# A change to a kernel

A Trainium2 kernel in raw Bass. Each change is traced through the code before it is run; then its result is given, and at the end why.

## The inputs

From the reference program:

~~~python
D_MODEL = 1024
BATCH = 1
SEQ = 512
DEPTH = 2
N_MIXERS = 2
N_A = (DEPTH + 1) // 2
N_B = DEPTH // 2
MLA_HEADS = 16
MLA_Q_RANK = 512
MLA_KV_RANK = 256
MLA_NOPE = 64
MLA_ROPE = 32
MLA_V = 64
MLA_IN = MLA_Q_RANK + MLA_KV_RANK + MLA_ROPE
DSA_HEADS = 16
DSA_KV_HEADS = 4
DSA_GROUP = DSA_HEADS // DSA_KV_HEADS
DSA_HEAD_DIM = 64
IDX_HEADS = 8
IDX_DIM = 64
TOPK_MAX = 256
DSA_IN = (DSA_HEADS * DSA_HEAD_DIM + 2 * DSA_KV_HEADS * DSA_HEAD_DIM
          + IDX_HEADS * IDX_DIM + IDX_DIM + IDX_HEADS)
MEM_LEN = 256
XA_HEADS = 4
XA_HEAD_DIM = D_MODEL // XA_HEADS
FFN_HIDDEN = -(-8 * D_MODEL // (3 * 256)) * 256
REL_BUCKETS = 32
REL_MAX_DIST = 128
Q_BLOCK = 128
ROPE_BASE = 10000.0
LN_EPS = 1e-5
RMS_EPS = 1e-6
ALPHA = (2 * DEPTH) ** 0.25
BETA = (8 * DEPTH) ** -0.25
gather_rows = jax.vmap(lambda table, idx: table[idx])
DEPTH_2 = 1
ATTN_W = D_MODEL // 2
N_ATTN_HEADS = 8
HEAD_DIM = ATTN_W // N_ATTN_HEADS
POOL_W = D_MODEL - ATTN_W
D_FF = 2816
CONV_W = 3
def setup_inputs(seed=0):
    out = dict(first_inputs(seed))
    for name, value in second_inputs(seed + 1).items():
        if name != "x":
            out[name + "_2"] = value
    return out
def setup_inputs(seed=0):
    import zlib
    import numpy as np
    out = dict(_drawn_inputs(seed))
    spreads = {}
    factors = {'mla_q_norm': 8.0,
     'mla_kv_norm': 8.0,
     'norm1_g_2': 8.0,
     'norm2_g_2': 8.0,
     'pool_scale_2': 3.237,
     'ffn_conv_b_2': 8.0,
     'final_g_2': 2.878}
    for name, (base, spread) in spreads.items():
        noise = np.random.default_rng([zlib.crc32(name.encode()), seed]).standard_normal(out[name].shape)
        drawn = base * np.exp(spread * noise) if base else spread * noise
        out[name] = __import__('jax').numpy.asarray(drawn.astype(out[name].dtype))
    for name, factor in factors.items():
        out[name] = (out[name] * factor).astype(out[name].dtype)
    return out
~~~

## The kernel

This version passes the check below. Parts that the changes do not touch are left out, as marked.

~~~python
from contextlib import ExitStack
import numpy as np
import concourse.bass as bass
from concourse import mybir
ALU = mybir.AluOpType
ACT = mybir.ActivationFunctionType
F32 = mybir.dt.float32
F32R = mybir.dt.float32r
BF16 = mybir.dt.bfloat16
I32 = mybir.dt.int32
P = 128
S, D, MEM = 512, 1024, 256
# ... lines 13 to 28 left out
UW = 2048
STAGES = [
    ("x_in", 0, 8), ("mla_in", 4, 7), ("mla_ukv", 2, 16), ("mla_uq", 4, 12), ("mla_o", 4, 8),
    ("xa_kv0", 8, 16), ("xa_q0", 4, 8), ("xa_o0", 4, 8),
    ("ffn_in0", 22, 44), ("ffn_down0", 11, 0),
    ("dsa_qi", 2, 4), ("dsa_ki", 1, 3), ("dsa_q", 4, 8), ("dsa_k", 1, 2), ("dsa_v", 1, 4), ("dsa_k2", 0, 4), ("dsa_o", 4, 8),
    ("xa_kv1", 8, 16), ("xa_q1", 4, 8), ("xa_o1", 4, 8),
    ("ffn_in1", 22, 44), ("ffn_down1", 11, 0),
    ("fox_u", 2, 4), ("fox_f", 1, 1), ("fox_qk", 4, 8), ("fox_v", 2, 8), ("fox_pool", 1, 4), ("fox_o", 4, 8),
    ("ffn_in2", 22, 44), ("ffn_down2", 11, 0),
]
UNIT0, TILE0, UNITS, TILES = {}, {}, {}, {}
_u, _t = 0, 4
for _name, _nu, _nt in STAGES:
    UNIT0[_name], TILE0[_name], UNITS[_name], TILES[_name] = _u, _t, _nu, _nt
    _u, _t = _u + _nu, _t + _nt
N_UNITS = _u
LOADS = {"mla_uq": 8, "mla_ukv": 4}
LOADED = []
for _name, _nu, _ in STAGES:
    for _ in range(_nu):
        LOADED.append((LOADED[-2] if len(LOADED) > 1 else 0) + 16 * LOADS.get(_name, 2))
STEP0 = {"mla": 4, "xa0": 68, "dsa": 84, "xa1": 148, "fox": 164}
# ... lines 52 to 115 left out
def build_program(nc, A, consts, out):
    ctx = ExitStack()
    with ctx:
# ... lines 119 to 125 left out
        def at(name, shape, offset, dt=F32):
# ... lines 127 to 132 left out
        RAW = keep("RAW", [P, 2, UW])
        WH = keep("WH", [P, 2, UW], F32R)
        WL = keep("WL", [P, 2, UW], F32R)
# ... lines 136 to 254 left out
        w_loaded = [sem("w_loaded0"), sem("w_loaded1")]
        slot_cleared = sem("slot_cleared")
        w_hi = sem("w_hi")
        w_split = sem("w_split")
        tile_ready = sem("tile_ready")
# ... lines 260 to 308 left out
        keys_padded = sem("keys_padded")
# ... lines 310 to 363 left out
        half_split = sem("half_split")
# ... lines 365 to 379 left out
        KV_CHUNKS = {3: (0, 1), 4: (2, 3), 5: (4, 5), 6: (6,), 7: (7,)}
        MOD_S = 11
        BOFF = [0, 128, 384, 768]
        AXX = mybir.AxisListType.X
        PBUF = {"mla": PB_M, "xa0": PB_X, "xa1": PB_X, "dsa": PB_D, "fox": PB_F}
        PTB = {"mla": PT_M, "xa0": PT_X, "xa1": PT_X, "dsa": PT_D, "fox": PT_F}
        def logits_bank(name, i):
            return bank[i // 2 % 2][:, MEM * (i % 2):] if name[:2] == "xa" else bank[i % 4][:, :]
        def turned_bank(name, i):
            return bank[(2 if name[:2] == "xa" else 4) + i % 2]
        def head_rows(hh):
            return slice(64 * (hh % 2), 64 * (hh % 2) + 64)
        EVEN0 = {"mla_o": 1, "fox_o": 1 + HEADS // 2}
        W_HALF = [slice(0, UW // 2), slice(UW // 2, UW)]
# ... lines 394 to 399 stand in the diff
            return ap.bitcast(F32)
        def chunks(w, rows=P):
            return w.rearrange("(c p) n -> p c n", p=rows)
        def wide(w, c0):
            wv = chunks(w)
            def unit(i, raw):
                r = raw.rearrange("p (c n) -> p c n", n=256)
                cols = bass.ds(i * 256 + c0, 256)
                return [(r[:, 0:4], wv[:, 0:4, cols]), (r[:, 4:8], wv[:, 4:8, cols])]
            return unit
        def narrow(w, c0, n):
            wv = chunks(w)
            def unit(i, raw):
                r = raw[:, 0:DC * n].rearrange("p (c n) -> p c n", n=n)
# ... lines 414 to 452 left out
        SOURCES = {
            "mla_uq": uq, "mla_ukv": ukv, "mla_o": wide(A["mla_w_o"][0], 0),
# ... lines 455 to 457 left out
            "fox_u": wide(fox_w, 1544), "fox_pool": pool_w, "fox_o": wide(A["w_out_2"][0], 0),
            "ffn_in2": gated(A["ffn_up_2"][0]), "ffn_down2": rows(A["ffn_down_2"][0]),
        }
        for layer in range(DEPTH):
            SOURCES[f"xa_kv{layer}"] = wide(A["xa_w_kv"][layer], 0)
            SOURCES[f"xa_q{layer}"] = wide(A["xa_w_q"][layer], 0)
# ... lines 464 to 467 left out
        def _(sp):
# ... lines 469 to 477 left out
            def load(name, i, j):
                u0 = UNIT0[name]
                slot = (u0 + j) % 2
                src = SOURCES[name] if name in SOURCES else None
                if not (isinstance(i, int) and u0 + i < 2):
                    sp.wait_ge(w_split, i + (u0 - 1))
                parts = src(i, RAW[:, slot, :])
                for dst, part in parts:
                    sp.dma_start(dst, part).then_inc(w_loaded[slot], 16)
            def mla_staging():
                half = slice(NOPE, NOPE + ROPE)
                sp.wait_ge(c_split, 6)
                sp.wait_ge(tile_free, TILE0["mla_uq"] + 3)
# ... lines 491 to 493 left out
                def group(g, first):
                    for hh in range(4):
                        lo = NOPE * (hh % 2)
                        if not first:
                            sp.wait_ge(logits_ready, g * 16 + (STEP0["mla"] - 16 + 4 * hh + 4))
# ... lines 499 to 502 left out
                        if hh % 2:
                            if not first:
                                sp.wait_ge(av_done, g * 16 + (STEP0["mla"] - 16 + 4 * hh + 4))
# ... lines 506 to 557 left out
        def by_pairs(eng, nu, body):
            if nu > 2:
                with eng.Fori(0, nu // 2) as pair:
                    for j in range(2):
                        body(pair * 2 + j, j)
            else:
                for i in range(nu // 2 * 2):
                    body(i, i)
            if nu % 2:
                body(nu - 1, 0)
        def split_hi(act, u, par, wait):
            act.wait_ge(w_loaded[par], wait[2])
            if wait[0] is not None:
                act.wait_ge(wait[0], wait[1])
            nc.scalar.activation(WH[:, par, :], RAW[:, par, :], ACT.Copy).then_inc(w_hi, 1)
        def split_lo(dve, u, par):
            dve.wait_ge(w_hi, u + 1)
            nc.vector.tensor_tensor(WL[:, par, :], RAW[:, par, :], f32(WH[:, par, :]),
                                    ALU.subtract).then_inc(w_split, 1)
        def next_hi(act, name, i, j, used, count):
            u = UNIT0[name] + 2
            if isinstance(i, int) and u + i >= N_UNITS:
                return
            par = (UNIT0[name] + j) % 2
            loads = LOADED[u + i] if isinstance(i, int) else (i - j) * 16 + LOADED[u + j]
            split_hi(act, u + i, par, (used, count, loads))
        def next_lo(dve, name, i, j):
            u = UNIT0[name] + 2
            if isinstance(i, int) and u + i >= N_UNITS:
                return
            split_lo(dve, u + i, (UNIT0[name] + j) % 2)
        @block.tensor
        def _(pe):
# ... lines 591 to 609 left out
            def wcols(slot, n, k0, k1, nch=DC):
                return [(WH[:, slot, c * n + k0:c * n + k1], WL[:, slot, c * n + k0:c * n + k1]) for c in range(nch)]
            def xpairs(hi=XH, lo=XL, nch=DC, c0=0):
                return [(hi[:, c0 + c, :], lo[:, c0 + c, :]) for c in range(nch)]
            def wait_unit(name, i):
                pe.wait_ge(w_split, i + (UNIT0[name] + 1))
            def wide_stage(name, xs, fill=None, order=range(DC), behind=None, halves=False, amid=None):
                def first():
                    wait_unit(name, 0)
                    slot = UNIT0[name] % 2
# ... lines 620 to 629 left out
                def unit(i, j):
                    wait_unit(name, i)
                    slot = (UNIT0[name] + j) % 2
# ... lines 633 to 638 left out
                if halves:
                    in_halves(name, xs, fill, amid)
                    by_pairs(pe, UNITS[name] - 2, lambda i, j: unit(i + 2, j))
                elif fill is None:
                    by_pairs(pe, UNITS[name], unit)
                else:
# ... lines 645 to 648 left out
                    by_pairs(pe, UNITS[name] - 2, lambda i, j: unit(i + 2, j))
# ... lines 650 to 678 left out
            def in_halves(name, xs, fill, amid=None):
                t = TILE0[name]
                slots = [(UNIT0[name] + u) % 2 for u in range(2)]
# ... lines 682 to 750 left out
            def attention(name, groups, heads, logits, av, o_free, staged):
                steps = 4 * heads
                s0 = STEP0[name]
                xa = name[:2] == "xa"
                def do_logits(g, i):
                    staged("qk", g, i)
                    pe.wait_ge(max_done, g * steps + (s0 + (i // 2 * 2 - 2 if xa else i - 3)))
                    logits(g, i, logits_bank(name, i)).then_inc(logits_ready, 1)
                def do_turn(g, i):
# ... lines 760 to 762 left out
                    for kb in range(2 if xa else i % 4 + 1):
# ... lines 764 to 771 left out
                def tick(at):
                    ahead = (at(4),)
                    if xa:
# ... lines 775 to 800 left out
            slot = UNIT0["mla_in"] % 2
            wait_unit("mla_in", 0)
            for c in range(DC):
                pe.wait_ge(x_split, FILL0["x0"] + max(c, 1) + 1)
                for k in range(2):
                    w = slice(256 * c + P * k, 256 * c + P * k + P)
                    ops = [(a[:, slot, w], b[:, c, :]) for a, b in ((WH, XH), (WH, XL), (WL, XH))]
# ... lines 808 to 815 left out
            def down_tiles(i, first, n):
                wait_unit("mla_in", i)
                for k in range(n):
                    t = t0 + first + k
                    tile_start(t)
                    w = wcols((UNIT0["mla_in"] + i) % 2, P * n, P * k, P * k + P)
# ... lines 822 to 827 left out
            def up_keys_values(i):
                wait_unit("mla_ukv", i)
                slot = (UNIT0["mla_ukv"] + i) % 2
# ... lines 831 to 840 left out
            def rotate_queries(r):
                pe.wait_ge(tile_free, TILE0["mla_uq"] + 3 * (r - 1) + 1)
# ... lines 843 to 858 left out
            for i in range(4):
                wait_unit("mla_uq", i)
                slot = (UNIT0["mla_uq"] + i) % 2
                for n, k in enumerate((2, 0, 1)):
                    t = TILE0["mla_uq"] + 3 * i + n
# ... lines 864 to 890 left out
            attention("mla", 4, 4, mla_logits, head_av("mla", pair_of_heads(V_M)), o_split("mla_o", FILL0["mla_o"]),
                      mla_staged)
            wide_stage("mla_o", xpairs(), "mla_o", behind=memory_turn(0))
            def cross_attention(layer, stage):
# ... lines 895 to 897 left out
                def unit(first):
                    def one(i, j):
                        v = i + first
                        wait_unit(name, v)
                        slot = (UNIT0[name] + j) % 2
# ... lines 903 to 920 left out
                by_pairs(pe, 4, unit(4))
                wide_stage(f"xa_q{layer}", xpairs(), f"ln{3 * layer}")
# ... lines 923 to 937 left out
                def o_free(pe, g, i):
                    if i in (8, 12):
                        pe.wait_ge(x_split, FILL0[f"xa{layer}_o"] + i // 2 - 2)
                attention(f"xa{layer}", 1, 4, logits, av, o_free, not_staged)
                wide_stage(f"xa_o{layer}", xpairs(), f"xa{layer}_o")
                half_norm(f"ln{3 * layer + 1}", (tile_free, TILE0[f"xa_o{layer}"] + DC))
            def down_stage(f):
                name = f"ffn_down{f}"
                def unit(i, j, first, last):
                    wait_unit(name, i)
                    pe.wait_ge(hid_split, i * 2 + (FC * f + 2))
                    slot = (UNIT0[name] + j) % 2
                    for n in (6, 7, 0, 1, 2, 3, 4, 5) if first else range(DC):
# ... lines 951 to 953 left out
                        for c in range(2):
                            x = i * 2 + c
                            w = [h[:, slot, D * c + P * n:D * c + P * n + P] for h in (WH, WL)]
# ... lines 957 to 984 left out
            slot = UNIT0["dsa_ki"] % 2
# ... lines 986 to 1008 left out
            for i in range(4):
                wait_unit("dsa_q", i)
                slot = (UNIT0["dsa_q"] + i) % 2
# ... lines 1012 to 1029 left out
            slot = UNIT0["dsa_k"] % 2
# ... lines 1031 to 1035 left out
            row_tiles(TILE0["dsa_v"], wcols(UNIT0["dsa_v"] % 2, 256, 0, 256), 256)
# ... lines 1037 to 1078 left out
            pe.wait_ge(keys_padded, 2)
# ... lines 1080 to 1087 left out
            slot = UNIT0["fox_f"] % 2
# ... lines 1089 to 1092 left out
            for i in range(2):
                wait_unit("fox_v", i)
                row_tiles(TILE0["fox_v"] + 4 * i, wcols((UNIT0["fox_v"] + i) % 2, 256, 0, 256), 256)
            wait_unit("fox_pool", 0)
            slot = UNIT0["fox_pool"] % 2
            for g in range(4):
                t = TILE0["fox_pool"] + g
                tile_start(t)
                pe.wait_ge(pool_split, g + 1)
                three(bank[t % 4][:, :], [(WH[:, slot, P * g:P * g + P], WL[:, slot, P * g:P * g + P])],
# ... lines 1103 to 1106 left out
            pe.wait_ge(keys_padded, 4)
# ... lines 1108 to 1114 left out
            attention("fox", 1, 8, fox_logits, head_av("fox", pair_of_heads(VF)), o_split("fox_o", FILL0["fox_o"] + 4),
# ... lines 1116 to 1143 left out
        def _(act):
# ... lines 1145 to 1150 left out
            split_hi(act, 0, 0, (None, 0, LOADED[0]))
# ... lines 1152 to 1155 left out
            split_hi(act, 1, 1, (None, 0, LOADED[1]))
            def after_unit(name, i, j, tiles_through):
                next_hi(act, name, i, j, tile_ready, tiles_through)
            t0 = TILE0["mla_in"]
            def down_out(i, first, dsts):
# ... lines 1161 to 1163 left out
                after_unit("mla_in", i, i, t0 + first + len(dsts))
# ... lines 1165 to 1197 left out
            deviation(1, KVRANK, 2)
            gains((4, 5), 1, 2)
            down_out(3, 5, (CR[:, 2, :], CR[:, 3, :]))
            squares((0, 1, 2, 3), 3)
            up_out(0, range(8))
            after_unit("mla_ukv", 0, 0, TILE0["mla_ukv"] + 8)
            deviation(0, QRANK, 7)
            up_out(1, range(4))
            gains((0, 1, 2, 3), 4, 10)
            up_out(1, range(4, 8))
            after_unit("mla_ukv", 1, 1, TILE0["mla_ukv"] + 16)
            for i in range(4):
                for n, k in enumerate((2, 0, 1)):
                    t = TILE0["mla_uq"] + 3 * i + n
# ... lines 1212 to 1218 stand in the diff
                xa = name[:2] == "xa"
                def exps(g, i):
                    w = MEM if xa else P * (i % 4) + P
                    if scale is None:
                        act.wait_ge(max_done, g * steps + (s0 + i + 1))
                    else:
                        act.wait_ge(negmax_done, g * steps + (s0 + i + 1))
                    low, by = (MX, -1.0) if scale is None else (NM, scale)
                    pb = PBUF[name][:, i % 4, 0:w]
                    nc.scalar.activation(pb, pb, ACT.Exp, bias=low[:, i % 4:i % 4 + 1], scale=by,
                                         accum_out=RS[:, i % 4:i % 4 + 1]).then_inc(exp_done, 1)
                def evac(g, i):
                    w = MEM if xa else P * (i % 4) + P
                    act.wait_ge(turned, g * steps + (s0 + i + 1))
                    act.wait_ge(av_done, g * steps + (s0 + i - 1))
                    copy(PTB[name][:, i % 2, 0:w], turned_bank(name, i)[:, 0:w]).then_inc(pt_done, 1)
                def outs(g, i):
                    if xa:
# ... lines 1237 to 1239 left out
                                out_tile(0, i // 4 * 2 + d)
                    elif i % 4 == 3:
                        act.wait_ge(av_done, g * steps + (s0 + i + 1))
                        out_tile(g, i // 4)
                def tick(at):
                    for op, step in ((exps, at(0)), (evac, at(-2)), (after, at(-3)), (outs, at(-3 if xa else -4))):
                        if step is not None and op is not None:
                            op(*step)
                pipeline(act, groups, steps, 3 if xa else 4, 0, tick)
            def o_hi(g, k):
                copy(XH[:, k, :], bank[4 + k % 4][:, :]).then_inc(x_hi, 1)
            def head_hi(g, hh):
                r = head_rows(hh)
# ... lines 1253 to 1258 stand in the diff
                    after_unit(name, i, j, i * 2 + (TILE0[name] + 2))
                by_pairs(act, UNITS[name], unit)
            def nothing(i, j):
                pass
            def proj_and_memory(stage, layer):
                for i in range(4):
                    if i == 2:
                        for n in range(4):
                            act.wait_ge(m_turned, 4 * layer + n + 1)
                            copy(MH[:, 2 * n:2 * n + 2, :],
                                 bank[4 + n][:, :].rearrange("p (c m) -> p c m", m=MEM)).then_inc(m_hi, 1)
                    after_unit(stage, i, i, TILE0[stage] + 2 * i + 2)
            def norm(name, ready, var_bank, g_col, b_col, out_to_x, hi, src, then=None, later=False, before=None, amid=None):
# ... lines 1272 to 1347 left out
            def cross_attention(layer, stage):
                proj_and_memory(stage, layer)
                name = f"xa_kv{layer}"
                def kv(first):
                    def unit(i, j):
# ... lines 1353 to 1361 left out
                        after_unit(name, v, j, v * 2 + (TILE0[name] + 2))
                    return unit
                def first_unit():
                    act.wait_ge(tile_free, TILE0[name])
                    kv(0)(0, 0)
                def next_units():
                    kv(0)(1, 1)
                    kv(0)(2, 0)
                shift = ln(3 * layer, bank[7], later=True, amid=(first_unit, next_units))
                for v in range(3, 8):
                    first = v // 4 * 4
                    kv(first)(v - first, v % 2)
                    for c in KV_CHUNKS[v]:
                        shift(c)
                q = f"xa_q{layer}"
                def queries(i, j):
# ... lines 1378 to 1385 stand in the diff
                    after_unit(f"xa_o{layer}", i, i, TILE0[f"xa_o{layer}"] + 2 * i + 2)
                half_ln(f"ln{3 * layer + 1}")
            def hidden(f):
                name = f"ffn_in{f}"
                def unit(i, j):
                    if f < DEPTH and not (isinstance(i, int) and i == 1):
                        mod_load(i + (MOD_N * f + 2))
                    b0, b1 = bank[(TILE0[name] + 2 * j) % 4], bank[(TILE0[name] + 2 * j + 1) % 4]
                    t = i * 2 + TILE0[name]
                    early = isinstance(i, int) and i < 2
                    if early:
                        after_unit(name, i, j, t + 2)
                        if f < DEPTH and i == 1:
                            mod_load(i + (MOD_N * f + 2))
# ... lines 1400 to 1412 left out
                    if f < 2 and not early:
                        after_unit(name, i, j, t + 2)
                    act.wait_ge(tile_free, t + 2)
                    copy(HH[:, bass.ds(i, 1), :], HF[:, j, :]).then_inc(hid_hi, 1)
                    if f == 2 and not early:
                        after_unit(name, i, j, t + 2)
                for i in range(2):
                    unit(i, i)
                by_pairs(act, FC - 2, lambda i, j: unit(i + 2, j))
# ... lines 1422 to 1433 left out
            for i in range(2):
                after_unit("dsa_qi", i, i, TILE0["dsa_qi"] + 2 * i + 2)
# ... lines 1436 to 1447 left out
            after_unit("dsa_ki", 0, 0, t + 3)
            for i in range(4):
# ... lines 1450 to 1459 left out
                after_unit("dsa_q", i, i, TILE0["dsa_q"] + 2 * i + 2)
# ... lines 1461 to 1464 left out
            after_unit("dsa_k", 0, 0, TILE0["dsa_k"] + 2)
# ... lines 1466 to 1511 left out
            after_unit("dsa_v", 0, 0, TILE0["dsa_v"] + 4)
# ... lines 1513 to 1530 left out
            for i in range(2):
                after_unit("fox_u", i, i, TILE0["fox_u"] + 2 * i + 2)
# ... lines 1533 to 1546 left out
            after_unit("fox_f", 0, 0, t + 1)
            for i in range(4):
# ... lines 1549 to 1556 left out
                after_unit("fox_qk", i, i, TILE0["fox_qk"] + 2 * i + 2)
                act.wait_ge(pool_dve, POOL_DONE[i])
                copy(PLH[:, i, :], PW[:, 0, :]).then_inc(pool_hi, 1)
            for i in range(2):
                for k in range(NQ):
                    t = TILE0["fox_v"] + 4 * i + k
                    act.wait_ge(tile_ready, t + 1)
                    copy(VF[:, k, 256 * i:256 * i + 256], bank[t % 4][:, 0:256]).then_inc(tile_free, 1)
                after_unit("fox_v", i, i, TILE0["fox_v"] + 4 * i + 4)
            for g in range(4):
                t = TILE0["fox_pool"] + g
                act.wait_ge(tile_ready, t + 1)
                sc = COLS["pool_scale"] + g
                nc.scalar.activation(UF[:, g, :], bank[t % 4][:, :], ACT.Copy, scale=COL[:, sc:sc + 1]).then_inc(tile_free, 1)
# ... lines 1571 to 1578 stand in the diff
            for i in range(4):
                gate_square(2 * i)
                if i < 3:
                    after_unit("fox_o", i, i, TILE0["fox_o"] + 2 * i + 2)
                    gate_square(2 * i + 1)
            for h in range(2):
                if h == 0:
                    act.wait_ge(half_in, 5)
                else:
                    act.wait_ge(tile_free, TILE0["fox_o"] + DC)
                nc.scalar.activation(half_square(DC - 1, h), XT[:, DC - 1, HALF[h]], ACT.Square).then_inc(gate_squared, 1)
            for h in range(2):
                half_deviation("rms2", h)
                half_shift("rms2", h)
# ... lines 1593 to 1616 left out
        def _(dve):
# ... lines 1618 to 1625 left out
            for c in range(DC):
                dve.wait_ge(x_upper, c + 1)
                nc.vector.tensor_tensor(XL[:, c, :], bank[c][:, :], f32(XH[:, c, :]), ALU.subtract).then_inc(x_split, 1)
# ... lines 1629 to 1645 left out
            for k in range(2):
# ... lines 1647 to 1655 left out
                if k == 0:
                    next_lo(dve, "mla_in", 0, 0)
# ... lines 1658 to 1672 left out
            def rank_lows(cs, count):
                for n, c in enumerate(cs):
                    dve.wait_ge(c_affine, count + 2 * n + 2)
                    nc.vector.tensor_tensor(CL[:, c, :], CR[:, c, :], f32(CH[:, c, :]), ALU.subtract).then_inc(c_split, 1)
# ... lines 1677 to 1680 left out
                nc.vector.tensor_tensor(RP[:, 1, :], bank[4 + r % 2][:, :], SIN[:, :], ALU.mult).then_inc(rope_dve, 1)
                dve.wait_ge(rope_dve, 3 * r + 2)
                nc.vector.tensor_tensor(KR[:, :] if r == 0 else x, RP[:, 0, :], RP[:, 1, :], ALU.add).then_inc(rope_dve, 1)
                dve.wait_ge(rope_dve, 3 * r + 3)
            for i in range(1, 3):
                next_lo(dve, "mla_in", i, i)
            normalise_rank(1, (4, 5), 0)
            rank_lows((4, 5), 2)
            next_lo(dve, "mla_in", 3, 3)
            dve.wait_ge(trig_act, 1)
            rope(0)
            next_lo(dve, "mla_ukv", 0, 0)
            normalise_rank(0, (0, 1, 2, 3), 3)
            rank_lows((0, 1, 2, 3), 10)
# ... lines 1695 to 1701 stand in the diff
                s0 = STEP0[name]
                xa = name[:2] == "xa"
                def maxima(g, i):
                    w = MEM if xa else P * (i % 4) + P
                    pb = PBUF[name][:, i % 4, 0:w]
                    dve.wait_ge(turned, g * steps + (s0 + i - 3))
                    in1 = bias(g, i)
                    dve.wait_ge(logits_ready, g * steps + (s0 + (i // 2 * 2 + 2 if xa else i + 1)))
                    dve.sem_inc(logits_seen, 1)
                    negated = name != "mla"
                    nc.vector.tensor_tensor_reduce(pb, logits_bank(name, i)[:, 0:w], in1, -scale if negated else 1.0,
                                                   -TAKEN if negated else TAKEN, ALU.add, ALU.min if negated else ALU.max,
                                                   MX[:, i % 4:i % 4 + 1]).then_inc(max_done, 1)
                def negate(g, i):
                    if name != "mla":
# ... lines 1717 to 1723 left out
                def normalise(g, i):
                    w = MEM if xa else P * (i % 4) + P
# ... lines 1726 to 1728 left out
                def outs(g, i):
                    if out_tile is None:
                        return
                    if xa:
# ... lines 1733 to 1737 left out
                def tick(at):
                    for op, step in ((before, at(0)), (invert, at(0)), (normalise, at(0)), (maxima, at(LAG)), (negate, at(LAG)),
                                     (outs, at(-4 if xa else -5))):
# ... lines 1741 to 1745 left out
                pipeline(dve, groups, steps, 4 if xa else 5, LAG, tick)
            dve.wait_ge(x_kept, DC)
            def o_lo(fill, hi0):
                def out_tile(g, k):
                    dve.wait_ge(x_hi, hi0 + k + 1)
                    nc.vector.tensor_tensor(XL[:, k, :], bank[4 + k % 4][:, :], f32(XH[:, k, :]),
                                            ALU.subtract).then_inc(x_split, 1)
                return out_tile
            def head_lo(fill, hi0):
                def out_tile(g, hh):
                    r, pair = head_rows(hh), bass.ds(g * 2 + hh // 2, 1)
                    if hh % 2:
                        dve.wait_ge(x_hi, g * 2 + (hi0 + hh // 2 + 1))
                    else:
                        dve.wait_ge(even_hi, g * 2 + (EVEN0[fill] + hh // 2))
                    nc.vector.tensor_tensor(XL[r, pair, :], bank[6 + hh % 2][r, :], f32(XH[r, pair, :]),
                                            ALU.subtract).then_inc(x_split if hh % 2 else even_split, 1)
                return out_tile
# ... lines 1764 to 1769 stand in the diff
                        t = i * 2 + (TILE0[stage] + k)
                        b = bank[(TILE0[stage] + 2 * j + k) % 4]
                        c = bass.ds(i * 2 + k, 1)
                        dve.wait_ge(tile_ready, t + 1)
                        if stage in ("xa_o0", "xa_o1", "fox_o") and (i, k) == (3, 1):
                            for h, cols in enumerate(HALF):
                                last = DC - 1
                                if gain is None:
                                    ins = nc.vector.scalar_tensor_tensor(
                                        out=ZB[:, last, cols], in0=XT[:, last, cols], scalar=ALPHA, in1=b[:, cols],
                                        op0=ALU.mult, op1=ALU.add)
                                else:
                                    ins = nc.vector.scalar_tensor_tensor(
# ... lines 1783 to 1792 left out
                    if split_last or not (isinstance(i, int) and i == 3):
                        next_lo(dve, stage, i, j)
# ... lines 1795 to 1798 left out
            def norm(name, src, mean_bank, ready, last_lo=None):
                k = NORM_I[name]
                if mean_bank is not None:
                    dve.wait_ge(mean_ready, k + 1)
                    for c in range(DC):
                        dve.wait_ge(*ready(c))
                        nc.vector.tensor_tensor(ZB[:, c, :], ZB[:, c, :], mean_bank[:, :], ALU.subtract).then_inc(centred, 1)
# ... lines 1806 to 1809 left out
            def half_centre(name, ready, h):
                dve.wait_ge(half_mean, CENTRED[name, h] + 1)
                for c in range(DC):
                    dve.wait_ge(*ready(c))
                    z = ZB[:, c, HALF[h]]
                    nc.vector.tensor_tensor(z, z, bank[4 + 2 * h][:, HALF[h]], ALU.subtract).then_inc(half_centred, 1)
            def shared_lo(name):
                u, cols = SHARED[name], W_HALF[0]
                dve.wait_ge(w_hi, u + 1)
                dve.wait_ge(w_part, SHARED_N[name])
                nc.vector.tensor_tensor(WL[:, u % 2, cols], RAW[:, u % 2, cols], f32(WH[:, u % 2, cols]),
                                        ALU.subtract).then_inc(w_split, 1)
# ... lines 1822 to 1824 left out
            def half_low(name, h, src, c):
                dve.wait_ge(half_hi, 8 * SPLIT[name, h] + c + 1)
                nc.vector.tensor_tensor(XL[:, c, HALF[h]], src[:, c, HALF[h]], f32(XH[:, c, HALF[h]]),
                                        ALU.subtract).then_inc(half_split, 1)
# ... lines 1829 to 1846 left out
            def low(fill, src, c):
                dve.wait_ge(x_hi, c + (x_hi0(fill) + 1))
                tile = bass.ds(c, 1)
                nc.vector.tensor_tensor(XL[:, tile, :], src[:, tile, :], f32(XH[:, tile, :]),
                                        ALU.subtract).then_inc(x_split, 1)
# ... lines 1852 to 1875 left out
                nc.vector.tensor_reduce(MODP[:, bass.ds(n, 1), :], ACCT[:, :].rearrange("p (b r) -> p b r", r=32),
                                        AXX, ALU.add).then_inc(mod_step, 1)
            def cross_attention(layer, stage):
                def memory_lows(i):
                    for n in range(4) if i == 2 else ():
                        dve.wait_ge(m_hi, 4 * layer + n + 1)
                        nc.vector.tensor_tensor(ML[:, 2 * n:2 * n + 2, :],
                                                bank[4 + n][:, :].rearrange("p (c m) -> p c m", m=MEM),
                                                f32(MH[:, 2 * n:2 * n + 2, :]), ALU.subtract).then_inc(m_split, 1)
                def first_lows():
                    for v in range(3):
                        next_lo(dve, f"xa_kv{layer}", v, v % 2)
                ln_proj(3 * layer, stage, memory_lows, first_lows)
                for v in range(3, 8):
# ... lines 1890 to 1898 stand in the diff
                half_ln(f"ln{3 * layer + 1}", lambda c: (tile_free, TILE0[o] + c + 1))
            def mod_columns(f):
                m = slice(MOD_N * f, MOD_N * f + MOD_N)
                b = COLS["mod_b"]
                dve.wait_ge(mod_mm, f + 1)
                nc.vector.tensor_tensor(MODC[:, m], bank[5][:, S // 2:S // 2 + MOD_N], COL[:, b + MOD_N * f:b + MOD_N * f + MOD_N],
                                        ALU.add).then_inc(mod_out, 1)
            def hidden(f):
                name = f"ffn_in{f}"
                def unit(i, j):
                    b0, b1 = bank[(TILE0[name] + 2 * j) % 4], bank[(TILE0[name] + 2 * j + 1) % 4]
                    t = i * 2 + TILE0[name]
                    early = isinstance(i, int) and i < 2
                    if early:
                        next_lo(dve, name, i, j)
# ... lines 1914 to 1931 left out
                    if f < 2 and not early:
                        next_lo(dve, name, i, j)
                    dve.wait_ge(hid_hi, i + (FC * f + 1))
                    nc.vector.tensor_tensor(HL[:, bass.ds(i, 1), :], HF[:, j, :], f32(HH[:, bass.ds(i, 1), :]),
                                            ALU.subtract).then_inc(hid_split, 1)
                    if f == 2 and not early:
                        next_lo(dve, name, i, j)
# ... lines 1939 to 1942 left out
                by_pairs(dve, FC - 2, lambda i, j: unit(i + 2, j))
                down = f"ffn_down{f}"
                next_lo(dve, down, 0, 0)
                with dve.Fori(0, 4) as pair:
                    for j in range(2):
                        next_lo(dve, down, pair * 2 + (1 + j), 1 + j)
                opening = UNIT0[down] + 11
                for c in range(DC):
# ... lines 1951 to 1956 left out
                    elif f < 2:
                        nc.vector.scalar_tensor_tensor(out=ZB[:, c, :], in0=XT[:, c, :], scalar=ALPHA, in1=bank[c][:, :],
                                                       op0=ALU.mult, op1=ALU.add).then_inc(y_free, 1)
                        if c < 4:
                            cols = slice(UW // 4 * c, UW // 4 * c + UW // 4)
                            dve.wait_ge(w_hi, opening + 1)
                            ins = nc.vector.tensor_tensor(WL[:, opening % 2, cols], RAW[:, opening % 2, cols],
                                                          f32(WH[:, opening % 2, cols]), ALU.subtract)
                            if c == 3:
                                ins.then_inc(w_split, 1)
# ... lines 1967 to 1977 left out
            for i in range(2):
                next_lo(dve, "dsa_qi", i, i)
            next_lo(dve, "dsa_ki", 0, 0)
# ... lines 1981 to 2018 left out
            nc.vector.tensor_scalar(PQ[:, :], PK[:, :], KC[:, K_THR:K_THR + 1], None, ALU.subtract).then_inc(offsets_done, 1)
# ... lines 2020 to 2052 left out
            for h in range(2):
                nc.vector.memset(K_D[64 - 64 * h:128 - 64 * h, h, :], 0.0).then_inc(keys_padded, 1)
# ... lines 2055 to 2057 left out
            dve.wait_ge(w_split, UNIT0["dsa_v"] + 2)
            next_lo(dve, "dsa_v", 0, 0)
# ... lines 2060 to 2084 left out
            for i in range(2):
                next_lo(dve, "fox_u", i, i)
            next_lo(dve, "fox_f", 0, 0)
            dve.wait_ge(tile_free, TILE0["fox_f"] + 1)
            dve.wait_ge(f_act, 3)
            nc.vector.scalar_tensor_tensor(out=FG[:, 2, :], in0=FG[:, 0, :], scalar=0.0, in1=FG[:, 1, :],
                                           op0=ALU.min, op1=ALU.subtract).then_inc(f_dve, 1)
# ... lines 2092 to 2100 left out
            for g, w in enumerate(WINDOWS):
# ... lines 2102 to 2113 left out
                nc.vector.tensor_tensor(PW[:, 0, 0:16], PW[:, 0, 0:16], u[:, 0:16], ALU.subtract)
                pool(nc.vector.scalar_tensor_tensor(out=PW[:, 0, 16:S], in0=src[:, 16:S], scalar=1.0 / w, in1=u[:, 16:S],
                                                    op0=ALU.mult, op1=ALU.subtract))
                dve.wait_ge(pool_hi, g + 1)
                nc.vector.tensor_tensor(PLL[:, g, :], PW[:, 0, :], f32(PLH[:, g, :]), ALU.subtract).then_inc(pool_split, 1)
                next_lo(dve, "fox_qk", g, g)
            heads = slice(0, FOXH)
            dve.wait_ge(f_dve, 4)
            nc.vector.tensor_scalar(FG[heads, 0, :], FG[heads, 3, :], 8.0, None, ALU.mult).then_inc(f_dve, 1)
            for k in range(3):
                dve.wait_ge(f_dve, 5 + 2 * k)
                nc.vector.tensor_copy(F3[heads, 0, k, :], FG[heads, k, :]).then_inc(f_dve, 1)
                dve.wait_ge(f_dve, 6 + 2 * k)
                if k < 2:
                    nc.vector.tensor_tensor(FG[heads, k + 1, :], FG[heads, k, :], F3[heads, 0, k, :],
                                            ALU.subtract).then_inc(f_dve, 1)
            nc.vector.tensor_scalar(F3[heads, 1, :, :], F3[heads, 0, :, :], -1.0, None, ALU.mult).then_inc(f_dve, 1)
            for i in range(2):
                next_lo(dve, "fox_v", i, i)
# ... lines 2133 to 2140 stand in the diff
                if h == 0:
                    dve.wait_ge(w_upper, 1)
                else:
                    dve.wait_ge(w_hi, u + 1)
                ins = nc.vector.tensor_tensor(WL[:, u % 2, cols], RAW[:, u % 2, cols], f32(WH[:, u % 2, cols]), ALU.subtract)
                if h:
                    ins.then_inc(w_split, 1)
                half_finish("rms2", h, XT, ZB)
            hidden(2)
            dve.wait_ge(end_std, 2)
            for b, right in ((1, 0), (3, 0), (0, 1), (2, 1)):
                dve.wait_ge(f_mm, NQ * right + b + 1)
                nc.vector.tensor_scalar(ON[:, b, S * right:S * right + S], bank[5 + b if right else b][:, :], RI[:, b:b + 1],
                                        None, ALU.mult).then_inc(out_dve, 1)
        @block.gpsimd
        def _(pool):
            nc.gpsimd.memset(RAW[:, 1, DC * P:], 0.0).then_inc(slot_cleared, 1)
# ... lines 2158 to 2180 left out
                nc.gpsimd.tensor_tensor(XT[:, c, :], f32(XH[:, c, :]), f32(XL[:, c, :]), ALU.add).then_inc(x_kept, 1)
            def mean_sum(idx, tile):
                for c in range(1, MEAN_TILES[idx]):
                    pool.wait_ge(*tile(c))
                    if c > 1:
                        pool.wait_ge(z_summed, SUMMED[idx] - MEAN_TILES[idx] + c)
                    nc.gpsimd.tensor_tensor(ZS[:, :], ZB[:, 0, :] if c == 1 else ZS[:, :], ZB[:, c, :],
                                            ALU.add).then_inc(z_summed, 1)
            def half_highs(name, h, src):
                for c in range(DC):
                    pool.wait_ge(half_affine, affine_step(name, h, c))
                    nc.gpsimd.tensor_copy(XH[:, c, HALF[h]], src[:, c, HALF[h]]).then_inc(half_hi, 1)
            def shared_lo(name):
                u, cols = SHARED[name], W_HALF[1]
# ... lines 2195 to 2200 stand in the diff
                mean_sum(idx, lambda c: (y_free, DC * f + c + 1))
            def cross_attention(layer):
                name = f"xa{layer}"
                pool.dma_start(MN[:, :, :], A["mem"][0].rearrange("(b p) d -> p b d", p=P)).then_inc(mem_in, 16)
                proj_sum(3 * layer, ("mla_o", "dsa_o")[layer])
                k = NORM_I[f"ln{3 * layer}"]
                pool.wait_ge(mean_ready, k + 1)
                for c in range(1, DC):
                    pool.wait_ge(squared, 8 * k + c + 1)
                    if c > 1:
# ... lines 2211 to 2220 stand in the diff
            shared_lo("ln2")
            for h in range(2):
                half_highs("ln2", h, XT)
            pool.wait_ge(y_free, DC)
            pool.dma_start(PI[:, :], A["positions"].broadcast_to((P, S))).then_inc(rel_in, 16)
            nc.gpsimd.memset(RB[:, :, :], 0.0).then_inc(pool_zero, 1)
            pool.wait_ge(pool_zero, 1)
            for k in range(4):
                b = BUCKETS * k
                pool.dma_start(RB[b:b + BUCKETS, 0, :], A["rel_bias"]).then_inc(rel_in, 16)
                pool.dma_start(RB[b + 1:b + BUCKETS, 1, :], A["rel_bias"][0:BUCKETS - 1, :]).then_inc(rel_in, 16)
                pool.dma_start(RB[b:b + 1, 2, :], A["rel_bias"][BUCKETS - 1:BUCKETS, :]).then_inc(rel_in, 16)
            pool.wait_ge(rel_in, 16 * 13)
            n_rel = [0]
# ... lines 2235 to 2243 left out
            rel(nc.gpsimd.tensor_tensor(DW[:, 0, 0, :], RB[:, 0, :], RB[:, 1, :], ALU.subtract))
            rel(nc.gpsimd.tensor_tensor(DW[:, 1, 0, :], DW[:, 0, 0, :], RB[:, 2, :], ALU.add))
            rel(nc.gpsimd.tensor_scalar(DW[:, 1, 0, :], DW[:, 1, 0, :], 0.5, None, ALU.mult))
            for v in range(2):
                for k in range(3):
                    rel(nc.gpsimd.tensor_copy(DB[:, v, k, :], DW[:, v, k, :]))
                    rel(nc.gpsimd.tensor_tensor(DW[:, v, k + 1, :], DW[:, v, k, :], DB[:, v, k, :], ALU.subtract))
# ... lines 2251 to 2253 left out
            for name, n in (("dsa_q", 4), ("dsa_k", 1)):
                for i in range(n):
                    u = UNIT0[name] + i + 2
                    pool.wait_ge(w_split, u)
                    pool.wait_ge(w_hi, u + 1)
                    nc.gpsimd.tensor_tensor(WL[:, u % 2, :], RAW[:, u % 2, :], f32(WH[:, u % 2, :]),
                                            ALU.subtract).then_inc(w_split, 1)
# ... lines 2261 to 2289 left out
                    nc.gpsimd.tensor_tensor(half_square(c, h), x, x, ALU.mult).then_inc(x_squared["pool"], 1)
                half_highs("rms1", h, ZB)
            pool.wait_ge(y_free, 2 * DC)
            for g in (GQ, GK):
                nc.gpsimd.memset(g[:, :, :], 0.0).then_inc(gates_set, 1)
            pool.wait_ge(gates_set, 2)
            for g in (GQ, GK):
                nc.gpsimd.memset(g[0:6, :, :], 1.0).then_inc(gates_set, 1)
            nc.gpsimd.memset(KO[0:64, :, :], 0.0).then_inc(keys_padded, 1)
            pool.wait_ge(half_split, 8 * SPLIT["rms1", 1] + 8)
            nc.gpsimd.memset(QF[64:128, 4:8, :], 0.0).then_inc(keys_padded, 1)
            pool.wait_ge(gates_set, 4)
            pool.wait_ge(f_dve, 11)
# ... lines 2303 to 2308 stand in the diff
                    pool.wait_ge(gate_summed, c - 1)
                nc.gpsimd.tensor_tensor(ZS[:, :], SQ2[0][:, 0, :] if c == 1 else ZS[:, :], SQ2[c // 4][:, c % 4, :],
                                        ALU.add).then_inc(gate_summed, 1)
            u = UNIT0["fox_o"] + 5
            pool.wait_ge(w_loaded[u % 2], LOADED[u])
            pool.wait_ge(tile_ready, TILE0["fox_o"] + DC)
            pool.wait_ge(w_hi, u)
            for cols, done in zip(W_HALF, (w_upper, w_hi)):
                nc.gpsimd.tensor_copy(WH[:, u % 2, cols], RAW[:, u % 2, cols]).then_inc(done, 1)
            for h in range(2):
                half_highs("rms2", h, ZB)
            for c in range(1, DC - 1):
                pool.wait_ge(end_squared, c + 1)
                if c > 1:
# ... lines 2323 to 2345 left out
~~~

## The check

Each version is built for the chip and then run in the instruction-level simulator with its race detector on. The run must end, and the outputs must be finite and agree with the reference within bounds. A version can fail by a data race, a semaphore race, a deadlock, NaN or inf, wrong values, a read of memory that it has not written, or a refusal by the build. The simulator fills memory that was never written with NaN and refuses most reads of bytes that still belong to an earlier tile.

## Change 1, to the kernel above

~~~diff
--- before.py
+++ after.py
@@ -394,6 +394,8 @@
         SHARED = {"ln1": UNIT0["xa_o0"] + 5, "ln2": UNIT0["ffn_down0"] + 12,
                   "ln4": UNIT0["xa_o1"] + 5, "ln5": UNIT0["ffn_down1"] + 12}
         SHARED_N = {n: k + 1 for k, n in enumerate(SHARED)}
+        POOL_UNIT = {"mla": UNIT0["mla_uq"] + 5, "xa0": UNIT0["xa_q0"] + 5, "xa1": UNIT0["xa_q1"] + 5,
+                     "fox": UNIT0["fox_pool"] + 2}
         def half_square(c, h):
             return SQ2[c // 4][:, c % 4, HALF[h]]
         def f32(ap):
@@ -1212,7 +1214,8 @@
                     act.wait_ge(tile_ready, t + 1)
                     dst = QN[:, 2 * i + k, :] if k < 2 else QR[:, i, :]
                     copy(dst, bank[t % 4][:, :]).then_inc(tile_free, 1)
-                after_unit("mla_uq", i, i, TILE0["mla_uq"] + 3 * i + 3)
+                if i < 3:
+                    after_unit("mla_uq", i, i, TILE0["mla_uq"] + 3 * i + 3)
             def attention(name, groups, heads, scale, out_tile, after=None):
                 steps = 4 * heads
                 s0 = STEP0[name]
@@ -1253,6 +1256,7 @@
                 copy(XH[r, bass.ds(g * 2 + hh // 2, 1), :], bank[6 + hh % 2][r, :]).then_inc(x_hi if hh % 2 else even_hi, 1)
             log_exp_tables()
             attention("mla", 4, 4, MLA_SCALE, head_hi)
+            act.wait_ge(w_hi, POOL_UNIT["mla"] + 1)
             def wide_units(name, per_unit, pairs=None):
                 def unit(i, j):
                     per_unit(i, j)
@@ -1378,8 +1382,12 @@
                     for k in range(2):
                         act.wait_ge(tile_ready, i * 2 + (TILE0[q] + k + 1))
                         copy(QX[:, bass.ds(i * 2 + k, 1), :], bank[(TILE0[q] + 2 * j + k) % 4][:, :]).then_inc(tile_free, 1)
-                wide_units(q, queries)
+                for i in range(4):
+                    queries(i, i)
+                    if i < 3:
+                        after_unit(q, i, i, TILE0[q] + 2 * i + 2)
                 attention(f"xa{layer}", 1, 4, None, o_hi)
+                act.wait_ge(w_hi, POOL_UNIT[f"xa{layer}"] + 1)
                 for i in range(4):
                     if i in (0, 3):
                         mod_load(MOD_N * layer + i // 3)
@@ -1571,8 +1579,8 @@
             for g in range(4):
                 act.wait_ge(tile_free, TILE0["fox_pool"] + g + 1)
                 copy(XH[:, 4 + g, :], UF[:, g, :]).then_inc(x_hi, 1)
-            after_unit("fox_pool", 0, 0, TILE0["fox_pool"] + 4)
             attention("fox", 1, 8, None, head_hi)
+            act.wait_ge(w_hi, POOL_UNIT["fox"] + 1)
             def gate_square(c):
                 act.wait_ge(tile_free, TILE0["fox_o"] + c + 1)
                 nc.scalar.activation(SQ2[c // 4][:, c % 4, :], XT[:, c, :], ACT.Square).then_inc(gate_squared, 1)
@@ -1695,7 +1703,8 @@
             next_lo(dve, "mla_ukv", 1, 1)
             for i in range(4):
                 rope(i + 1)
-                next_lo(dve, "mla_uq", i, i)
+                if i < 3:
+                    next_lo(dve, "mla_uq", i, i)
             dve.wait_ge(c_act, 1)
             def attention(name, groups, heads, scale, bias, out_tile, before=None):
                 steps = 4 * heads
@@ -1764,6 +1773,7 @@
             def x_hi0(fill):
                 return FILL0[fill] - 8
             attention("mla", 4, 4, MLA_SCALE, lambda g, i: cm(i % 4), head_lo("mla_o", x_hi0("mla_o")))
+            dve.wait_ge(w_split, POOL_UNIT["mla"] + 1)
             def proj_units(stage, gain=None, split_last=True, between=None):
                 def unit(i, j):
                     for k in range(2):
@@ -1890,9 +1900,11 @@
                     next_lo(dve, f"xa_kv{layer}", v, v % 2)
                     for c in KV_CHUNKS[v]:
                         low(f"ln{3 * layer}", XT, c)
-                by_pairs(dve, 4, lambda i, j: next_lo(dve, f"xa_q{layer}", i, j))
+                for i in range(3):
+                    next_lo(dve, f"xa_q{layer}", i, i)
                 attention(f"xa{layer}", 1, 4, (D // 4) ** -0.5, lambda g, i: KC[:, K_CM:K_CM + MEM],
                           o_lo(f"xa{layer}_o", x_hi0(f"xa{layer}_o")))
+                dve.wait_ge(w_split, POOL_UNIT[f"xa{layer}"] + 1)
                 o = f"xa_o{layer}"
                 proj_units(o, split_last=False,
                            between=lambda i: mod_products(MOD_N * layer + i - 2, i - 2) if i >= 2 else None)
@@ -2133,8 +2145,8 @@
             for g in range(4):
                 dve.wait_ge(x_hi, x_hi0("fox_o") + g + 1)
                 nc.vector.tensor_tensor(XL[:, 4 + g, :], UF[:, g, :], f32(XH[:, 4 + g, :]), ALU.subtract).then_inc(x_split, 1)
-            next_lo(dve, "fox_pool", 0, 0)
             attention("fox", 1, 8, 0.125, lambda g, i: cm(i % 4), head_lo("fox_o", x_hi0("fox_o") + 4))
+            dve.wait_ge(w_split, POOL_UNIT["fox"] + 1)
             proj_units("fox_o", gain=16, split_last=False)
             u = UNIT0["fox_o"] + 5
             for h, cols in enumerate(W_HALF):
@@ -2195,6 +2207,16 @@
                 pool.wait_ge(w_hi, u + 1)
                 nc.gpsimd.tensor_tensor(WL[:, u % 2, cols], RAW[:, u % 2, cols], f32(WH[:, u % 2, cols]),
                                         ALU.subtract).then_inc(w_part, 1)
+            def attention_unit(name, tiles_through):
+                u = POOL_UNIT[name]
+                pool.wait_ge(w_loaded[u % 2], LOADED[u])
+                pool.wait_ge(tile_ready, tiles_through)
+                pool.wait_ge(w_hi, u)
+                nc.gpsimd.tensor_copy(WH[:, u % 2, :], RAW[:, u % 2, :]).then_inc(w_hi, 1)
+                pool.wait_ge(w_split, u)
+                pool.wait_ge(w_hi, u + 1)
+                nc.gpsimd.tensor_tensor(WL[:, u % 2, :], RAW[:, u % 2, :], f32(WH[:, u % 2, :]),
+                                        ALU.subtract).then_inc(w_split, 1)
             def proj_sum(idx, stage):
                 mean_sum(idx, lambda c: (tile_free, TILE0[stage] + c + 1))
             def down_sum(idx, f):
@@ -2211,10 +2233,12 @@
                         pool.wait_ge(sq_summed, 8 * k + c)
                     nc.gpsimd.tensor_tensor(ZS[:, :], SQ[:, 0, :] if c == 1 else ZS[:, :], SQ[:, c % 4, :],
                                             ALU.add).then_inc(sq_summed, 2 if c == 1 else 1)
+                attention_unit(name, TILE0[f"xa_q{layer}"] + TILES[f"xa_q{layer}"])
                 proj_sum(3 * layer + 1, f"xa_o{layer}")
                 shared_lo(f"ln{3 * layer + 1}")
                 for h in range(2):
                     half_highs(f"ln{3 * layer + 1}", h, XT)
+            attention_unit("mla", TILE0["mla_uq"] + TILES["mla_uq"])
             pool.wait_ge(av_done, STEP0["mla"] + 64)
             cross_attention(0)
             down_sum(2, 0)
@@ -2303,6 +2327,8 @@
             for k in range(3):
                 for sign, dst in ((0, GQ[k:k + 1, :, :]), (1, GK[3 + k:4 + k, :, :])):
                     pool.dma_start(dst, F3[0:FOXH, sign, k, :]).then_inc(gates_in, 16)
+            pool.wait_ge(keys_padded, 4)
+            attention_unit("fox", TILE0["fox_pool"] + TILES["fox_pool"])
             for c in range(1, DC - 1):
                 pool.wait_ge(gate_squared, c + 1)
                 if c > 1:
~~~

### Trace

1. The hunks in diff order.
   - `POOL_UNIT`: new unit numbers for mla, xa0, xa1 and fox.
   - ACT `mla_uq`: the split made after the last unit is dropped (WH, `w_hi`).
   - ACT after the mla attention: a wait on `w_hi`.
   - ACT xa queries: the runtime loop becomes a static one of four, with three splits, and a `w_hi` wait follows the attention.
   - ACT fox: `after_unit("fox_pool", ...)` is removed and a `w_hi` wait is added after the attention.
   - DVE: the matching `next_lo` calls are dropped (WL, `w_split`), and `w_split` waits are added after the mla, xa and fox attentions.
   - Pool: `attention_unit` writes WH and WL from RAW and increments `w_hi` and `w_split`. It is called before `av_done` (mla), after the square sums (xa) and after the gate DMAs (fox, with a `keys_padded` wait).

2. Are the unit numbers the ones that were dropped? Summing STAGES gives UNIT0 of mla_uq = 6, mla_o = 10, xa_q0 = 22, xa_o0 = 26, dsa_q = 66, xa_q1 = 84, xa_o1 = 88, fox_v = 132, fox_pool = 134, fox_o = 135. `next_hi` splits `UNIT0 + 2 + i`. With i = 3, mla_uq gives 11, xa_q0 gives 27 and xa_q1 gives 89; fox_pool with i = 0 gives 136. POOL_UNIT is 6+5 = 11, 22+5 = 27, 84+5 = 89 and 134+2 = 136. All four agree, and each is the second unit of its `o` stage.

3. The `w_hi` count at mla. ACT's last split before the attention is i = 2, unit 10, leaving `w_hi` = 11. Pool does `pool.wait_ge(w_hi, u)` with u = 11, copies, and makes it 12. ACT waits for 12 before `after_unit("mla_o", 0, ...)`, which is unit 12. No two engines can increment at the same level, so a wait for 11, 12 or 13 has one possible source.

4. The `w_split` count at mla. DVE finishes unit 10 with 11. Pool waits for `w_split` 11 and its own `w_hi` 12, subtracts, and gives 12. DVE waits `POOL_UNIT["mla"] + 1` = 12, then unit 12 waits for `w_hi` 13. The same numbers shifted hold for xa0: 27 then 28 on both semaphores, with ACT and DVE resuming at unit 28. For xa1 it is 89 then 90. For fox, ACT and DVE reach 136 through `fox_v` i = 1 (unit 135), Pool gives 137, and `fox_o` goes on with 137, 138 and 139. The existing Pool copy of unit 140 then waits for `w_hi` 140, as it should.

5. Could Pool overwrite a slot that is still being read? Unit 11 takes slot 1, last used by unit 9, the fourth mla_uq unit. Pool waits for `tile_ready` at `TILE0["mla_uq"] + 12`, every tile of that stage. The Trainium skill's PSUM page says that an update attached to an engine instruction fires on its completion, and its TensorE page says matmuls complete in program order, so all readers of unit 9 are done. For xa0 the count is TILE0 + 8 and slot 27 % 2 = 1 held unit 25; for fox TILE0 + 4 and slot 0 held unit 134. All closed by that wait. Earlier writers of WH and WL in the slot are ordered by `w_hi` ≥ u and `w_split` ≥ u.

6. RAW under Pool's two reads. The copy waits `w_loaded[u % 2]` at LOADED[u]. The next load of the slot is unit 13, and `load` waits `w_split` ≥ i + u0 − 1 = 12, which only Pool's subtraction supplies. So the DMA cannot overwrite RAW while Pool reads it, nor can its increments help meet the LOADED[11] wait. All three `o` stages use `wide`, whose two parts fill 8 × 256 = 2048 columns, so the full-width copy meets no unloaded word.

7. Does Pool's second instruction see its first? The GPSIMD page warns that consecutive Pool instructions are not a barrier between cores; here `pool.wait_ge(w_hi, u + 1)` stands between them, and each core reads its own partitions anyway. The operands lie in SBUF, so Pool may touch them; the F32R copy and the subtraction have the same form as the printed fox_o unit 140 and dsa_q code.

8. Deadlock at mla. ACT now waits after the attention for Pool. What does Pool need? A loaded unit 11 (`w_split` ≥ 10), the mla_uq tiles, `w_hi` 11 and `w_split` 11, all produced before the attention. The SP order between staging and loads is partly left out, but ACT formerly needed unit 11 loaded before its first exp, so that load is not behind the attention's later groups. Unit 13's load, wherever it stands, waits on Pool, which waits on nothing from the attention because the call precedes `pool.wait_ge(av_done, ...)`. No cycle.

9. Deadlock at xa. Pool's call follows the `sq_summed` loop, which the layer norm needs, and precedes `proj_sum`, which waits for xa_o tiles. The queries' tiles need units up to 25, split by ACT and DVE earlier. PE's first xa_o unit needs `w_split` 27 from DVE; its second needs 28 from Pool. It runs forward.

10. Deadlock at fox. `pool.wait_ge(keys_padded, 4)` counts two DVE memsets of K_D and two Pool memsets of KO and QF, all issued earlier. The gate DMAs that feed the attention are issued before the call. The fox_pool tiles need `pool_split`, which DVE drives. Nothing printed there waits for Pool's later `gate_summed`.

11. The static query loop on ACT. Bank index `(TILE0[q] + 2 * j + k) % 4` with j = 2 gives 2·2 = 4, the same as j = 0 modulo 4; j = 3 matches j = 1. The slot `(UNIT0 + j) % 2` is equal too, and LOADED[u + i] for unit 26 equals 2·16 + LOADED[24], since two loads of 16 add 32 per slot per pair. Each bank is still copied after `tile_ready`.

12. Orders lost with the removed waits. ACT's dropped `tile_ready` wait repeats its per-tile waits. DVE loses `w_hi` ≥ 12, hence its order after ACT's last mla_uq copies. Does it need it? Its next shared data come through `logits_ready`, with `c_act` and `x_kept` kept; the last ACT copies only write QN, QR or QX, live buffers that cannot share bytes with the probabilities. PE never took an order from this split: even step 3 of the mla logits asks only for `max_done` ≥ 4, the level before the attention. In fox, DVE's reads of XH keep their `x_hi` waits. The staged lines of PE are left out, but the change does not touch them.

13. Later reuse of Pool's bytes. ACT's unit 13 overwrites WH slot 1 after `tile_ready` of mla_o i = 1, and PE reached that through `w_split` ≥ 12, so Pool's write precedes it. DVE's WL write follows `w_hi` 14.

14. Weighing. No printed line yields a fault. The riskiest access is Pool's full-slot write of WH and WL during an attention, closed by `pool.wait_ge(tile_ready, tiles_through)` with the paired `w_hi` and `w_split` handovers. What remains uncertain is the left-out SP order. The forecast is a pass.

Verdict before the run: it passes the check (chance of passing: 85 in 100).

### Result

The version passed the check.

## Why change 1 passed

A near version failed with a data race:

~~~text
RaceCondition: Serialization hazard (Pool instruction with Q7 core 0 writing SBUF partitions 64-79 then Pool instruction with Q7 core 4 writing SBUF partitions 64-79): the earlier instruction is Pool instruction #289 and engine Pool is only synchronized with Pool instructions through #287 when the current instruction issues; two Q7 cores both reading, or both writing, the same 16 SBUF partitions at the same time can corrupt data and hang the Pool engine (seen on trn2 hardware). Make the Pool engine wait for the earlier instruction's completion before it issues the current one.
Earlier instruction:
[cut]
~~~

From that version to this one:

~~~diff
--- before.py
+++ after.py
@@ -2328,4 +2328,5 @@
                 for sign, dst in ((0, GQ[k:k + 1, :, :]), (1, GK[3 + k:4 + k, :, :])):
                     pool.dma_start(dst, F3[0:FOXH, sign, k, :]).then_inc(gates_in, 16)
+            pool.wait_ge(keys_padded, 4)
             attention_unit("fox", TILE0["fox_pool"] + TILES["fox_pool"])
             for c in range(1, DC - 1):
~~~

The tightest place is on Pool, before the fox call. `nc.gpsimd.memset(QF[64:128, 4:8, :], 0.0)` starts at partition 64, so its Q7 core 0 writes partitions 64-79. The next Pool compute instruction is `attention_unit`'s `tensor_copy` over all 128 partitions, whose core 4 writes 64-79. The GPSIMD page says consecutive Pool instructions are no barrier between cores.

`pool.wait_ge(keys_padded, 4)` closes it: two DVE memsets of `K_D`, then Pool's of `KO` and `QF`, make four, so the count includes the QF memset's completion.

The near version lacks only that line and failed with core 0 against core 4 on partitions 64-79. Its #289 is likely the QF memset. "Synchronized through #287" fits `pool.wait_ge(gates_set, 4)`, which covers the gate memsets but neither later one. The call's `tile_ready` wait cannot substitute, because PE waits for `keys_padded` 4 only after the fox_pool tiles.

In the earlier passing kernel the next Pool compute waited for `gate_squared`. ACT raises that after fox attention, and PE enters that attention after its own `pe.wait_ge(keys_padded, 4)`.

On a chip. No chip run of this version is shown, and a pass in the simulator leaves that open.

The trace in hindsight. The forecast was right, but its reasons missed the deciding hazard. Step 10 counted `keys_padded` correctly and used it only against deadlock. Step 7 checked the copy against the subtraction, two full-height instructions, and never the copy against the QF memset starting at partition 64. Step 14 named the slot reuse as riskiest.

Step 6 is false in "All three `o` stages use `wide`": four are involved (mla_o, xa_o0, xa_o1, fox_o), and only mla_o and fox_o have a printed source.

Step 12 guessed that live buffers "cannot share bytes", since the offsets are left out; step 8 rested on left-out SP order. For this version the simulator's pass settles both doubts: it found no race and no deadlock.

Step 12 is also false in "PE never took an order from this split". Before the change DVE raised `max_done` 5, which step 4 of the mla logits waits for, only after `next_lo("mla_uq", 3, 3)`, and `wait_unit("mla_o", 1)` waits for `w_split` 12, which that call supplied. The `max_done` argument holds only for the first four logits steps.

To carry over. When a Pool compute instruction is moved behind another whose operand starts at a different partition, map both onto Q7 cores from their start partitions, and look for a wait on the earlier one's completion wherever different cores touch the same 16 partitions.
